# A change to a kernel

A Trainium2 kernel in Tile for eight cores. Each change is traced through the code before it is run; then its result is given, and at the end why.

## The reference

~~~python
import math
import jax, jax.numpy as jnp
from jax import lax
import numpy as np
D_MODEL = 1024
BATCH = 1
SEQ = 1024
DEPTH = 2
N_META = 16
BLOCK_Q = 128
N_A_LAYERS = DEPTH // 2
N_B_LAYERS = DEPTH - N_A_LAYERS
SB_HEADS = 16
SB_HEAD_DIM = D_MODEL // SB_HEADS
DIFF_HEADS = 8
DIFF_QK_DIM = D_MODEL // DIFF_HEADS // 2
DIFF_V_DIM = 2 * DIFF_QK_DIM
ROPE_DIM = DIFF_QK_DIM // 4
ROPE_THETA = 500000.0
D_FF = 4 * D_MODEL
EPS = 1e-6
kernel_name = "yoco_stickbreak_diffattn_hybrid"
def rmsnorm(x, g):
    xf = x.astype(jnp.float32)
    y = xf * lax.rsqrt(jnp.mean(xf * xf, axis=-1, keepdims=True) + EPS)
    return (y * g.astype(jnp.float32)).astype(x.dtype)
def rope_tables(T):
    inv_freq = jnp.power(ROPE_THETA, -jnp.arange(0, ROPE_DIM, 2, dtype=jnp.float32) / ROPE_DIM)
    ang = jnp.arange(T, dtype=jnp.float32)[:, None] * inv_freq[None, :]
    return jnp.cos(ang), jnp.sin(ang)
def apply_partial_rope(x, cos, sin):
    half = ROPE_DIM // 2
    x1 = x[..., :half]
    x2 = x[..., half:ROPE_DIM]
    c = cos[:, None, :]
    s = sin[:, None, :]
    return jnp.concatenate([x1 * c - x2 * s, x2 * c + x1 * s, x[..., ROPE_DIM:]], axis=-1)
def to_blocks(q):
    B, H, T, D = q.shape
    return q.reshape(B, H, T // BLOCK_Q, BLOCK_Q, D).transpose(2, 0, 1, 3, 4)
def from_blocks(o):
    NB, B, H, BQ, D = o.shape
    return o.transpose(1, 2, 0, 3, 4).reshape(B, H, NB * BQ, D)
def merge_heads(o):
    B, H, T, D = o.shape
    return o.transpose(0, 2, 1, 3).reshape(B, T, H * D)
def stick_breaking_attention(q, k, v):
    T = q.shape[2]
    scale = SB_HEAD_DIM ** -0.5
    kf = k.astype(jnp.float32)
    key_pos = jnp.arange(T)
    def one_block(args):
        qb, q0 = args
        z = jnp.einsum('bhqd,bhkd->bhqk', qb.astype(jnp.float32), kf) * scale
        q_pos = q0 + jnp.arange(BLOCK_Q)
        past = key_pos[None, :] < q_pos[:, None]
        log_keep = jnp.where(past, jax.nn.log_sigmoid(-z), 0.0)
        after = lax.cumsum(log_keep, axis=3, reverse=True) - log_keep
        w = jnp.where(past, jnp.exp(jax.nn.log_sigmoid(z) + after), 0.0)
        return jnp.einsum('bhqk,bhkd->bhqd', w.astype(v.dtype), v)
    starts = jnp.arange(T // BLOCK_Q) * BLOCK_Q
    return from_blocks(lax.map(one_block, (to_blocks(q), starts)))
def differential_attention(q1, q2, k1, k2, v, lam):
    T = q1.shape[2]
    scale = DIFF_QK_DIM ** -0.5
    k1f = k1.astype(jnp.float32)
    k2f = k2.astype(jnp.float32)
    key_pos = jnp.arange(T)
    def one_block(args):
        q1b, q2b, q0 = args
        q_pos = q0 + jnp.arange(BLOCK_Q)
        causal = key_pos[None, :] <= q_pos[:, None]
        def probs(qb, kk):
            s = jnp.einsum('bhqd,bhkd->bhqk', qb.astype(jnp.float32), kk) * scale
            return jax.nn.softmax(jnp.where(causal, s, -jnp.inf), axis=-1)
        w = probs(q1b, k1f) - lam * probs(q2b, k2f)
        return jnp.einsum('bhqk,bhkd->bhqd', w.astype(v.dtype), v)
    starts = jnp.arange(T // BLOCK_Q) * BLOCK_Q
    return from_blocks(lax.map(one_block, (to_blocks(q1), to_blocks(q2), starts)))
def squared_relu_mlp(x, g, w_in, w_out):
    h = rmsnorm(x, g)
    return jnp.square(jax.nn.relu(h @ w_in)) @ w_out
def setup_float32(seed: int = 0) -> dict:
    key = jax.random.key(0)
    ks = jax.random.split(key, 20)
    nrm = jax.random.normal
    f32 = jnp.float32
    def w(k, shape, fan_in):
        return nrm(k, shape, f32) * fan_in ** -0.5
    def gain(k, shape):
        return 1.0 + 0.05 * nrm(k, shape, f32)
    return {
        "x": nrm(ks[0], (BATCH, SEQ, D_MODEL), f32),
        "meta_tokens": nrm(ks[1], (N_META, D_MODEL), f32),
        "a_norm_g": gain(ks[2], (N_A_LAYERS, D_MODEL)),
        "a_w_qkv": w(ks[3], (N_A_LAYERS, D_MODEL, 3 * D_MODEL), D_MODEL),
        "a_w_o": w(ks[4], (N_A_LAYERS, D_MODEL, D_MODEL), D_MODEL),
        "kv_norm_g": gain(ks[5], (D_MODEL,)),
        "kv_w": w(ks[6], (D_MODEL, DIFF_HEADS * (2 * DIFF_QK_DIM + DIFF_V_DIM)), D_MODEL),
        "kv_k_norm_g": gain(ks[7], (2, DIFF_QK_DIM)),
        "b_norm_g": gain(ks[8], (N_B_LAYERS, D_MODEL)),
        "b_w_q": w(ks[9], (N_B_LAYERS, D_MODEL, DIFF_HEADS * 2 * DIFF_QK_DIM), D_MODEL),
        "b_q_norm_g": gain(ks[10], (N_B_LAYERS, 2, DIFF_QK_DIM)),
        "b_lambda": 0.1 * nrm(ks[11], (N_B_LAYERS, 4, DIFF_QK_DIM), f32),
        "b_subln_g": gain(ks[12], (N_B_LAYERS, DIFF_V_DIM)),
        "b_w_o": w(ks[13], (N_B_LAYERS, DIFF_HEADS * DIFF_V_DIM, D_MODEL), DIFF_HEADS * DIFF_V_DIM),
        "mlp_norm_g": gain(ks[14], (DEPTH, D_MODEL)),
        "mlp_w_in": w(ks[15], (DEPTH, D_MODEL, D_FF), D_MODEL),
        "mlp_w_out": w(ks[16], (DEPTH, D_FF, D_MODEL), D_FF),
    }
def reference_float32(x, meta_tokens, a_norm_g, a_w_qkv, a_w_o, kv_norm_g, kv_w, kv_k_norm_g,
              b_norm_g, b_w_q, b_q_norm_g, b_lambda, b_subln_g, b_w_o,
              mlp_norm_g, mlp_w_in, mlp_w_out):
    B, S, D = x.shape
    L = S + N_META
    pad = (-L) % BLOCK_Q
    meta = jnp.broadcast_to(meta_tokens.astype(x.dtype)[None], (B, N_META, D))
    h = jnp.concatenate([meta, x, jnp.zeros((B, pad, D), x.dtype)], axis=1)
    T = L + pad
    cos, sin = rope_tables(T)
    shared = None
    for layer in range(DEPTH):
        if layer < N_A_LAYERS:
            i = layer
            hn = rmsnorm(h, a_norm_g[i])
            qkv = (hn @ a_w_qkv[i]).reshape(B, T, 3, SB_HEADS, SB_HEAD_DIM)
            q = qkv[:, :, 0].transpose(0, 2, 1, 3)
            k = qkv[:, :, 1].transpose(0, 2, 1, 3)
            v = qkv[:, :, 2].transpose(0, 2, 1, 3)
            o = stick_breaking_attention(q, k, v)
            h = h + merge_heads(o) @ a_w_o[i]
        else:
            j = layer - N_A_LAYERS
            if shared is None:
                kvn = rmsnorm(h, kv_norm_g)
                kv = kvn @ kv_w
                kk = kv[..., :DIFF_HEADS * 2 * DIFF_QK_DIM].reshape(B, T, DIFF_HEADS, 2, DIFF_QK_DIM)
                k1 = apply_partial_rope(rmsnorm(kk[..., 0, :], kv_k_norm_g[0]), cos, sin)
                k2 = apply_partial_rope(rmsnorm(kk[..., 1, :], kv_k_norm_g[1]), cos, sin)
                vv = kv[..., DIFF_HEADS * 2 * DIFF_QK_DIM:].reshape(B, T, DIFF_HEADS, DIFF_V_DIM)
                shared = (k1.transpose(0, 2, 1, 3), k2.transpose(0, 2, 1, 3), vv.transpose(0, 2, 1, 3))
            k1, k2, vv = shared
            lam_init = 0.8 - 0.6 * math.exp(-0.3 * layer)
            lp = b_lambda[j].astype(jnp.float32)
            lam = jnp.exp(jnp.sum(lp[0] * lp[1])) - jnp.exp(jnp.sum(lp[2] * lp[3])) + lam_init
            hn = rmsnorm(h, b_norm_g[j])
            qq = (hn @ b_w_q[j]).reshape(B, T, DIFF_HEADS, 2, DIFF_QK_DIM)
            q1 = apply_partial_rope(rmsnorm(qq[..., 0, :], b_q_norm_g[j, 0]), cos, sin)
            q2 = apply_partial_rope(rmsnorm(qq[..., 1, :], b_q_norm_g[j, 1]), cos, sin)
            o = differential_attention(q1.transpose(0, 2, 1, 3), q2.transpose(0, 2, 1, 3), k1, k2, vv, lam)
            o = rmsnorm(o, b_subln_g[j]) * (1.0 - lam_init)
            h = h + merge_heads(o).astype(h.dtype) @ b_w_o[j]
        h = h + squared_relu_mlp(h, mlp_norm_g[layer], mlp_w_in[layer], mlp_w_out[layer])
    return h[:, N_META:N_META + S]
_drawn_inputs = setup_float32
def setup_float32(seed=0):
    import zlib
    import numpy as np
    out = dict(_drawn_inputs(seed))
    spreads = {}
    factors = {'kv_k_norm_g': 5.485, 'b_norm_g': 6.253, 'b_q_norm_g': 4.932, 'b_subln_g': 3.261}
    for name, (base, spread) in spreads.items():
        noise = np.random.default_rng([zlib.crc32(name.encode()), seed]).standard_normal(out[name].shape)
        drawn = base * np.exp(spread * noise) if base else spread * noise
        out[name] = __import__('jax').numpy.asarray(drawn.astype(out[name].dtype))
    for name, factor in factors.items():
        out[name] = (out[name] * factor).astype(out[name].dtype)
    return out
def setup_inputs():
    return {k: jnp.asarray(v).astype(jnp.bfloat16) for k, v in setup_float32(0).items()}
def reference(**inputs):
    out = reference_float32(**{k: v.astype(jnp.float32) for k, v in inputs.items()})
    return jax.tree.map(lambda v: v.astype(jnp.bfloat16), out)
~~~

## The kernel

This version passes the check below. Parts that the changes do not touch are left out, as marked.

~~~python
import math
from contextlib import ExitStack
import numpy as np
import ml_dtypes
import concourse.bass as bass
from concourse import mybir
D = 1024
NM = 16
LAM_INIT = 0.8 - 0.6 * math.exp(-0.3)
EPS = 1e-6
CORES = ("core_a", "core_b", "hbm")
GROUPS = [list(range(8))]
STARTS = [0, 272, 528, 784]
SIZES = [272, 256, 256, 256]
# ... lines 15 to 60 left out
def kernel(tc, ins, outs):
    nc = tc.nc
    F32, F16, BF = mybir.dt.float32, mybir.dt.float16, mybir.dt.bfloat16
# ... lines 64 to 67 left out
    x = ins["x"]
    f16np, b16np = _consts()
    cf_d = nc.inline_tensor(f16np, name="cf16")
    cb_d = nc.inline_tensor(b16np, name="cb16")
    with ExitStack() as st:
        wp = st.enter_context(tc.sbuf_pool(name="wp", bufs=1))
        sp = st.enter_context(tc.sbuf_pool(name="sp", bufs=2))
        ps = st.enter_context(tc.psum_pool(name="ps", bufs=2))
        ET = mybir.EngineType
        st.enter_context(tc.manual_schedule(engines={ET.PE, ET.Activation, ET.DVE, ET.SP, ET.Pool}))
        cur = ["x"]
        def O(e, d, after=(), pub=None, acq=None, rel=None, flex=None, pre=0.0, post=0.0):
            return dict(e=e, d=d, after=after, pub=pub, acq=acq, rel=rel, flex=flex, pre=pre, post=post)
        def T(fn, ops=(), deps=(), pub=None):
            return dict(fn=fn, ops=list(ops), deps=list(deps), pub=pub)
        def mmt(cols):
            return cols / 1950.0
# ... lines 85 to 88 left out
        def evac(n, after, rel, pub=None):
            return O("X", 0, after=after, rel=rel, pub=pub, flex=(a1t(n), d1(n)))
        eng = ["act"]
        def bank(shape, dt, nm):
            return ps.tile(shape, dt, name=nm + "_" + cur[0], tag="mm", bufs=3)
        def mm_psum():
            return bank([128, 512], F32, "mm")
        nc.scalar.preload_act_table_set("natural_log_exp_and_others")
        cf = wp.tile([128, f16np.shape[1]], F16, name="cf")
        cb = wp.tile([128, b16np.shape[1]], BF, name="cb")
        NF = 7 * 128
        idf, tri, nones, triM, nM0, nM1, rot = (cf[:, 128 * j : 128 * j + 128] for j in range(7))
# ... lines 101 to 106 stand in the diff
            n_pace[0] += 1
        def gvec(ap, n, name):
            t = wp.tile([128, n], BF, name=name + "b")
            with nc.allow_non_contiguous_dma("gain"):
                nc.sync.dma_start(out=t[:], in_=ap)
# ... lines 112 to 130 stand in the diff
            nc.sync.dma_start(out=xr[32 * c : 32 * c + 32, :], in_=x[0, bass.ds(pid * 32 + 256 * c, 32), :])
        load_w3(wqkv, 2, ins["a_w_qkv"][0, :, bass.ds(pid * 128 + 2048, 128)])
        nc.sync.dma_start(out=cb[:], in_=cb_d[:, :])
        nc.sync.dma_start(out=mr[:], in_=ins["meta_tokens"][bass.ds(pid * 2, 2), :])
        wo, win, wout = [], [], []
        for l in range(2):
            wo.append(wp.tile([128, D], BF, name="wo%d" % l))
            win.append(wp.tile([128, 8, 512], BF, name="win%d" % l))
            wout.append(wp.tile([128, 4, D], BF, name="wout%d" % l))
        def load_win(l):
            for q in range(4):
                nc.sync.dma_start(
                    out=win[l][:, 2 * q : 2 * q + 2],
                    in_=ins["mlp_w_in"][l, 256 * q : 256 * q + 256].rearrange("(c p) f -> p c f", p=128),
                )
        def load_wout(l):
            for q in range(4):
                nc.sync.dma_start(out=wout[l][:, q], in_=ins["mlp_w_out"][l, 128 * q : 128 * q + 128, :])
        eps_t = wp.tile([128, 1], F32, name="eps_t")
        nc.vector.memset(eps_t[:], EPS)
        ga32 = wp.tile([128, 8], F32, name="ga32")
        ln8_t = wp.tile([128, 1], F32, name="ln8_t")
        nc.vector.memset(ln8_t[:], -math.log(8.0))
        OFF = [0, 34, 66, 98]
        RS = [34, 32, 32, 32]
        hA = wp.tile([128, 8, 130], F32, name="hA")
        yTs = {}
        def hview(c, l):
            o = OFF[c] + (2 if c == 0 and l == 1 else 0)
            return hA[:, :, o : OFF[c] + RS[c]]
# ... lines 161 to 163 left out
        def rstd_rows(rows_ap, n, nm, on_dve):
            ss = sp.tile([128, 1], F32, name="ss" + nm, tag="ss", bufs=4)
            if on_dve:
                junk = sp.tile([128, D], BF, name="junk" + nm, tag="wq")
                nc.vector.scalar_tensor_tensor(junk[:n], rows_ap, 1.0, rows_ap, ALU.mult, ALU.mult, accum_out=ss[:n])
            else:
                junk = sp.tile([128, D], BF, name="junk" + nm, tag="wTB")
                nc.scalar.activation(junk[:n], rows_ap, ACT.Square, accum_out=ss[:n])
            return ss
        def rstd_rows2(ss, n, nm):
            lnv = sp.tile([128, 1], F32, name="lnv" + nm, tag="lnv", bufs=4)
            nc.scalar.activation(lnv[:n], ss[:n], ACT.Ln, bias=eps_t[:n], scale=1.0 / D)
            rs = sp.tile([128, 1], F32, name="rs" + nm, tag="rs0", bufs=4)
            nc.scalar.activation(rs[:n], lnv[:n], ACT.Exp, scale=-0.5)
            return rs
        def stage0():
            cur[0] = "stage0"
            warm = mm_psum()
            for _ in range(10):
# ... lines 183 to 203 stand in the diff
            ss = rstd_rows(xr[:], 128, "o", False)
            rs = rstd_rows2(ss, 128, "o")
            xn = own["xn"] = sp.tile([128, D], F16, name="xno", tag="xn", bufs=2)
            nc.vector.tensor_scalar(xn[:], xr[:], rs[:], None, ALU.mult)
        def own2():
            cur[0] = "own"
            pt = bank([128, 8, 128], F16, "pt")
            for d in range(8):
                nc.tensor.transpose(pt[:, d, :], own["xn"][:, 128 * d : 128 * d + 128], idf)
            gab = ga[:].unsqueeze(2)
            for c in range(1, 4):
                y = sp.tile([128, 8, 32], F16, name="y%d" % c, tag="y%d" % c, bufs=1)
                yT = sp.tile([128, 8, 8, 32], F16, name="yT%d" % c, tag="yT%d" % c, bufs=1)
                with tc.collective(replica_groups=GROUPS, shared_outs=[yT[:]], sems=1, stream="c%d" % c) as cc:
                    nc.vector.tensor_tensor(y[:], pt[:, :, 32 * c : 32 * c + 32], gab.broadcast_to([128, 8, 32]), ALU.mult)
                    (recv,) = cc.sems
                    inc = cc.remote_dma_broadcast_einops(yT[:], y[:], remote_sem=recv, repeat="R p c r -> S p c R r")
                    cc.wait_inc(recv, inc, acquire=[yT[:]])
                yTs[c] = yT[:].rearrange("p c R r -> p c (R r)")
            pace(y[0:1, 0, 0:16])
        def stage0b():
            cur[0] = "stage0b"
            pt = bank([128, 8, 128], BF, "pth")
            pm = bank([128, 8, 2], BF, "ptmh")
            for d in range(8):
                nc.tensor.transpose(pm[:, d, :], mr[:, 128 * d : 128 * d + 128], idb[:2, :2])
                nc.tensor.transpose(pt[:, d, :], xr[:, 128 * d : 128 * d + 128], idb)
            nc.vector.tensor_copy(hA[:, :, 0:2], pm[:])
            nc.vector.tensor_copy(hA[:, :, 2:130], pt[:])
        qT = wp.tile([128, 1040], F16, name="qT")
        kP = wp.tile([128, 2, 1040], F16, name="kP")
        vP = wp.tile([128, 9, 256], F16, name="vP")
        kM = wp.tile([128, 128], F16, name="kM")
        vM = wp.tile([128, 128], F16, name="vM")
        xM = wp.tile([128, 8, 48], F16, name="xM")
        nc.vector.memset(kM[:], 0.0)
# ... lines 240 to 248 stand in the diff
            if c:
                o = KT[t][0] - STARTS[c]
                return yTs[c][:, d, o : o + 128]
            if layer[0] == 0:
                return yTs[0][:, d, KT[t][0] : KT[t][0] + KT[t][1]]
            return yP[0][:, d, KT[t][0] : KT[t][0] + KT[t][1]]
        yP = [None]
        layer = [0]
        def in_order():
            layer[0] = 1
            yP[0] = sp.tile([128, 8, 272], F16, name="yP", tag="yP", bufs=1)
            v = yTs[0].rearrange("p c (R r) -> p c R r", r=34)
            nc.vector.tensor_copy(yP[0][:, :, 0:16].rearrange("p c (R r) -> p c R r", R=8), v[:, :, :, 0:2])
            nc.vector.tensor_copy(yP[0][:, :, 16:272].rearrange("p c (R r) -> p c R r", R=8), v[:, :, :, 2:34])
        def qkvA(c):
            P, n = STARTS[c], SIZES[c]
            L = []
            PS = {}
            def half(j):
                def f():
                    cur[0] = "qkvA_%d" % c
# ... lines 270 to 272 left out
                return T(f, [O('P', mmt(4 * n), ["x%d" % c], acq='mm')])
            def proj(j):
                xT = yTs[c]
                p = PS.pop(j)
                for d in range(4, 8):
                    nc.tensor.matmul(p[:, :n], wqkv[:, j, d], xT[:, d, :], start=False, stop=d == 7)
# ... lines 279 to 281 left out
            def fq():
                cur[0] = "qkvA_%d" % c
                for o, w, src in proj(0):
                    nc.vector.tensor_scalar(dst(qT[:, o : o + w], src), src, 0.125, None, ALU.mult)
            def fk():
                cur[0] = "qkvA_%d" % c
# ... lines 288 to 335 left out
        def a1(i):
# ... lines 337 to 340 left out
            S = ps.tile([128, 512], F32, name="S_" + cur[0], tag="S", bufs=4)
# ... lines 342 to 346 left out
            else:
                lo = max(kp - P, 0)
# ... lines 349 to 370 left out
        def a3(i):
# ... lines 372 to 374 left out
            S, w, lo, s = v["S"], v["w"], v["lo"], v["sp"]
# ... lines 376 to 407 left out
        def a4(i):
# ... lines 409 to 411 left out
            n, w, lo = SIZES[c], v["w"], v["lo"]
# ... lines 413 to 417 left out
            if t == 0:
                nc.tensor.matmul(acc_o[:, :n], vM[:], v["wT"][:, :n], start=False, stop=True, skip_group_check=True)
                oT = sp.tile([128, 272], F16, name="oT", tag="oT", bufs=2)
# ... lines 421 to 483 left out
        def rows(c, l):
# ... lines 485 to 491 left out
        def reduce_scatter(c, h, rsrc, w):
            rdst = sp.tile([128, w], F16, name="rdst%d" % c, tag="rdst%d" % (c if h == 0 else 0), bufs=1)
            with tc.collective(replica_groups=GROUPS, shared_outs=[rdst[:]], shared_ins=[rsrc[:]], sems=1, stream="c%d" % c) as cc:
                (recv,) = cc.sems
                inc = cc.remote_dma_broadcast_einops(
                    rdst[:], rsrc[:], remote_sem=recv, reduce="R p S f -> S p f", op=ALU.add
# ... lines 498 to 500 left out
        def norm_gather(c, l, g, name):
# ... lines 502 to 515 left out
            def n2():
# ... lines 517 to 519 left out
                with tc.collective(replica_groups=GROUPS, shared_outs=[yT[:]], sems=1, stream="c%d" % c) as cc:
# ... lines 521 to 523 left out
                    lnv = sp.tile([128, 34], F32, name="lnr", tag="lnr")
# ... lines 525 to 529 left out
                    inc = cc.remote_dma_broadcast_einops(yT[:], y[:], remote_sem=recv, repeat="R p c r -> S p c R r")
# ... lines 531 to 541 left out
        def out_tiles(c, l, name, cost, mm, first, kk):
# ... lines 543 to 545 left out
            L = []
# ... lines 547 to 549 left out
            def f(g):
                def pre():
                    cur[0] = name
                    P2[g] = mm_psum()
                    mm(P2[g][:, :n], g * per)
                def fn():
                    cur[0] = name
                    h, q = divmod(g * per, dh)
                    if q == 0:
                        rsrcs[c] = sp.tile([128, 8, dh * r], F16, name="rsrc%d" % c, tag="rsrc%d" % (c if h == 0 else 0), bufs=1)
                    if cost < 0.3 or per == 1:
                        p = mm_psum()
                        for b in range(per):
                            mm(p[:, b * n : b * n + n], g * per + b)
                    else:
                        p = P2.pop(g)
                        mm(p[:, n : 2 * n], g * per + 1)
                    dst = rsrcs[c][:].rearrange("p S (c r) -> p c S r", c=dh)[:, q : q + per]
                    src = p[:, : per * n].rearrange("p (c S r) -> p c S r", c=per, S=8)
# ... lines 569 to 574 left out
                return pre, fn
            for g in range(8 // per):
                pre, fn = f(g)
                dep = first if g == 0 else []
                work = mmt(n * kk)
                if cost >= 0.3 and per == 2:
                    L.append(T(pre, [O('P', work, dep, acq='mm')]))
                    ops = [O('P', work), evac(2 * n, [0], 'mm')]
                else:
                    ops = [O('P', per * work, dep, acq='mm'), evac(per * n, [0], 'mm')]
                h, q = divmod(g * per, dh)
                if q + per == dh:
                    ops += rs_ops(2, [1], "rs_" + name + "_h" * (h < nh - 1), 2.95 / nh)
                L.append(T(fn, ops))
            return L
        def proj_o(c, l):
# ... lines 591 to 597 stand in the diff
            hids = {}
            PS = {}
            def fin0(m):
                def fn():
                    cur[0] = "mlp%d_%d" % (l, c)
                    PS[m] = mm_psum()
                    for d in range(4):
                        nc.tensor.matmul(PS[m][:, :n], win[l][:, d, 128 * m : 128 * m + 128], yTs[c][:, d, :], start=d == 0, stop=False)
                return fn
            def fin1(m):
                def fn():
                    cur[0] = "mlp%d_%d" % (l, c)
                    if m == 0:
                        hids[0] = sp.tile([128, 4, 272], F16, name="hid", tag="hid")
                    p = PS.pop(m)
                    for d in range(4, 8):
                        nc.tensor.matmul(p[:, :n], win[l][:, d, 128 * m : 128 * m + 128], yTs[c][:, d, :], start=False, stop=d == 7)
                    rl = sp.tile([128, 272], F16, name="rl", tag="rl", bufs=3)
                    if eng[0] == "act":
                        nc.scalar.activation(rl[:, :n], p[:, :n], ACT.Relu)
                    else:
                        nc.vector.tensor_scalar(rl[:, :n], p[:, :n], 0.0, None, ALU.max)
                    nc.vector.tensor_tensor(hids[0][:, m, :n], rl[:, :n], rl[:, :n], ALU.mult)
# ... lines 621 to 633 stand in the diff
        nc.gpsimd.memset(qB[64:128, 0, :], 0.0)
        nc.gpsimd.memset(qB[0:64, 1, :], 0.0)
        WB = {}
        def normrope(c, j):
            P, n = (16, 256) if c == 0 and j == 2 else (STARTS[c], SIZES[c])
            v = {}
            def f0():
                cur[0] = "qkvB_%d" % c
                v["p"] = mm_psum()
                for d in range(4):
                    rhs = yTs[c][:, d, :] if c or j == 0 else perm(yTs[c][:, d, :])[1]
                    nc.tensor.matmul(v["p"][:, :n], WB["w"][:, j, d], rhs, start=d == 0, stop=False)
            def f1():
                cur[0] = "qkvB_%d" % c
                g2 = gl["q2" if j == 2 else "k2"]
                p = v["p"]
                for d in range(4, 8):
                    rhs = yTs[c][:, d, :] if c or j == 0 else perm(yTs[c][:, d, :])[1]
                    nc.tensor.matmul(p[:, :n], WB["w"][:, j, d], rhs, start=False, stop=d == 7)
                qg = sp.tile([128, 272], F16, name="qg", tag="qg")
                sq = sp.tile([128, 272], BF, name="sq2", tag="sq2")
                if c or j:
                    parts = [(qg[:, :n], sq[:, :n], p[:, :n])]
                else:
                    m, xx = perm(p[:, :n])
                    parts = [
                        tuple(a[:, lo:hi].rearrange("p (R r) -> p R r", R=8) for a in (qg, sq)) + (v_,)
                        for lo, hi, v_ in ((0, 16, m), (16, 272, xx))
                    ]
                for dq, ds_, src in parts:
                    nc.vector.tensor_scalar(dq, src, g2[:], None, ALU.mult)
                    nc.scalar.activation(ds_, src, ACT.Square)
                v["qg"], v["sq"] = qg, sq
            def f2():
                cur[0] = "qkvB_%d" % c
# ... lines 669 to 673 left out
                lnv = sp.tile([128, 272], F32, name="lnq", tag="lnq")
                nc.scalar.activation(lnv[:, :n], pm[:, :n], ACT.Ln, bias=eps_t[:])
                if j == 2:
                    nc.scalar.activation(lnv[:, :n], lnv[:, :n], ACT.Exp, scale=-0.5, bias=ln8_t[:])
                else:
                    nc.scalar.activation(lnv[:, :n], lnv[:, :n], ACT.Exp, scale=-0.5)
                nc.vector.tensor_tensor(qg[:, :n], qg[:, :n], cos[:, P : P + n], ALU.mult)
                t2 = sp.tile([128, 272], F16, name="t2", tag="t2")
                nc.vector.tensor_tensor(t2[:, :n], pr[:, :n], sin[:, P : P + n], ALU.mult)
                t3 = sp.tile([128, 272], F32, name="t3", tag="t3", bufs=1)
                nc.vector.tensor_tensor(t3[:, :n], qg[:, :n], t2[:, :n], ALU.add)
                if j == 2:
                    for s in range(2):
                        h = slice(64 * s, 64 * s + 64)
                        nc.vector.tensor_tensor(qB[h, s, P : P + n], t3[h, :n], lnv[h, :n], ALU.mult)
                else:
                    nc.vector.tensor_tensor(kB[:, P : P + n], t3[:, :n], lnv[:, :n], ALU.mult)
# ... lines 691 to 697 stand in the diff
                    O('A', a1t(n) + 0.09, [1], rel='mm'), O('A', a1t(n) + 0.04 + 0.09 * (j == 2), [2]),
                    O('V', 0.2), O('V', d1(n), [0], rel='mm'), O('V', d1(n), [5]),
                    O('V', d1(n) * (2 if j == 2 else 1), [3, 6], pub="kq%d_%d" % (j, c)),
                ]),
            )
        def qkvB(c):
            P = STARTS[c]
            k0, k1, k2 = normrope(c, 0)
            q0, q1, q2 = normrope(c, 2)
            def fv(t):
                def fn():
                    cur[0] = "qkvB_%d" % c
                    kp, kn = KT[t]
                    pv = mm_psum()
                    for d in range(8):
                        nc.tensor.matmul(pv[:kn, :128], vcols(c, d, t), WB["w"][:, 1, d], start=d == 0, stop=d == 7)
                    nc.vector.tensor_copy(vB[:kn, t, :], pv[:kn, :128])
                return T(fn, [O('P', mmt(1024), ["yPb"] if c == 0 else [], acq='mm'), O('V', 0.2, [0], pub="vB%d" % t, rel='mm')])
            vs = [fv(t) for t in CT[c]]
            return [k0, k1, q0, q1, k2] + ([T(in_order, [O('V', 0.75, pub="yPb")])] if c == 0 else []) + vs[:1] + [q2] + vs[1:]
        nlam = wp.tile([128, 1], F32, name="nlam")
        gsl = wp.tile([128, 1], F32, name="gsl")
        def attnB(c):
            P, n = STARTS[c], SIZES[c]
            V = {0: {}, 1: {}}
            box = {}
            def b1(u):
                def fn():
                    cur[0] = "attnB_%d" % c
                    v = V[u]
# ... lines 728 to 732 left out
                    while hi > 0:
                        lo = max(0, hi - 512)
                        pieces.append((lo, hi))
                        hi = lo
                    Ssb = sp.tile([128, 2, 1040], F32, name="Ssb", tag="Ssb", bufs=2)
                    mx = sp.tile([128, 2, 4], F32, name="mx", tag="mx")
                    for ip, (lo, hi) in enumerate(pieces):
                        w = hi - lo
                        for s in range(2):
                            S = ps.tile([128, 512], F32, name="S_" + cur[0], tag="S", bufs=4)
# ... lines 743 to 750 left out
                    pt = sp.tile([128, 2, 1040], F16, name="pt16", tag="pt16")
                    ds = sp.tile([128, 2], F32, name="ds", tag="ds")
# ... lines 753 to 759 left out
                while hi > 0:
                    lo = max(0, hi - 512)
# ... lines 762 to 769 left out
            def b3(u):
                def fn():
                    v = V[u]
                    pt, ds, nk = v["pt"], v["ds"], v["nk"]
# ... lines 774 to 777 left out
                    wq = sp.tile([128, 1040], F16, name="wq", tag="wq")
                    nc.vector.tensor_tensor(wq[:, :nk], pt[:, 0, :nk], pt[:, 1, :nk], ALU.add)
                    dg = sp.tile([128, 128], F16, name="dg", tag="dg")
# ... lines 781 to 783 left out
            def b4(u):
                t = 2 * c + u
                L = []
                def grp(js):
                    def fn():
                        cur[0] = "attnB_%d" % c
                        v = V[u]
                        wq, dg = v["wq"], v["dg"]
# ... lines 792 to 836 left out
            def b7():
# ... lines 838 to 841 left out
                lnv = sp.tile([128, 256], F32, name="lno", tag="lnq")
                nc.scalar.activation(lnv[:], pm[:, :256], ACT.Ln, bias=eps_t[:])
                nc.scalar.activation(lnv[:], lnv[:], ACT.Exp, scale=-0.5)
                oT = sp.tile([128, 272], F16, name="oT", tag="oT", bufs=2)
                nc.vector.scalar_tensor_tensor(oT[:, :256], acc_o[:, :256], gsl[:], lnv[:], ALU.mult, ALU.mult)
                oTs[c] = oT
            return [b1(0), b1(1), b3(0)] + b4(0) + [b3(1), b5(0)] + b4(1) + [b5(1), T(b6, [O('A', a1t(256), ["ob%d1" % c], pub="sqo%d" % c)]), T(b7, [
                O('P', mmt(256), ["sqo%d" % c], acq='mm'), O('A', a1t(256) + 0.09, [0], rel='mm'), O('A', a1t(256) + 0.04, [1]),
                O('V', 0.4, [2], rel='acc', pub="oT1_%d" % c),
            ])]
        def finish(c):
# ... lines 853 to 855 left out
            L = []
            def part(h):
                v = {}
                def n1():
                    rdst = rd.pop((c, h))
                    hb = v["hb"] = sp.tile([128, dh, 32], BF, name="hb", tag="hb", bufs=2)
                    nc.vector.tensor_tensor(hb[:], hview(c, 1)[:, dh * h : dh * h + dh], rdst[:].rearrange("p (c r) -> p c r", c=dh), ALU.add)
                def fn():
                    cur[0] = "finish_%d" % c
                    hb = v["hb"]
                    fd = sp.tile([32 * na, 8, 256], BF, name="fd", tag="yT%d" % (c if h == 0 else 0), bufs=1)
                    with tc.collective(replica_groups=GROUPS, shared_outs=[fd[:]], sems=1, stream="c%d" % (c if h == 0 else 0)) as cc:
                        pt = bank([32 * na, 2, 128], BF, "ptf")
                        for a in range(na):
                            for b in range(2):
                                nc.tensor.transpose(pt[32 * a : 32 * a + 32, b, :], hb[:, 2 * a + b, :], idb)
                        fin = sp.tile([32 * na, 256], BF, name="fin", tag="finr", bufs=2)
                        nc.vector.tensor_copy(fin[:], pt[:].rearrange("p c f -> p (c f)"))
                        (recv,) = cc.sems
                        inc = cc.remote_dma_broadcast_einops(fd[:], fin[:], remote_sem=recv, repeat="R p f -> S p R f")
                        cc.wait_inc(recv, inc, acquire=[fd[:]])
                    for a in range(na):
                        f0 = 512 * h + 256 * a
                        dst = out[0, 256 * c : 256 * c + 256, f0 : f0 + 256].rearrange("(R r) f -> r R f", R=8)
                        nc.sync.dma_start(out=dst, in_=fd[32 * a : 32 * a + 32])
                k = "%d%d" % (c, h)
                return [
                    T(n1, [O('V', d1(256 // nh), ["rs_mlp1_%d" % c + "_h" * (h < nh - 1)], pub="hb" + k)], ["fin%d0" % (c - 1)] if c else []),
                    T(fn, [O('P', 0.9 / nh, ["hb" + k], acq='mm'), O('V', 0.25, [0], rel='mm')]
                      + [O('G', 0.1, [1]), O('D', 1.5 / nh, [2], pre=0.4, post=0.35), O('D', 1.6 / nh, [3], pre=1.4, post=1.5, pub="fin" + k)]),
                ]
            for h in range(nh):
                L += part(h)
# ... lines 889 to 900 stand in the diff
            gl["q2"] = gvec(ins["b_q_norm_g"][0].rearrange("s (d o) -> (s d) o", o=1), 1, "gq2")
            gl["sub"] = gvec(ins["b_subln_g"][0].rearrange("(d o) -> d o", o=1), 1, "gsub")
# ... lines 903 to 914 stand in the diff
                nc.vector.tensor_tensor(w[:, j], w[:, j].bitcast(BF), g[:].unsqueeze(2).broadcast_to([128, 8, 128]), ALU.mult)
            return T(fn, [O("V", 1.14, ["wkvl"], pub="wkv" if j == 2 else None)])
        def loads2():
            load_win(1)
            load_wout(1)
        def lam():
            lpr = wp.tile([128, 2, 64], F32, name="lpr")
            l4 = gl["lam"][:].rearrange("p (a b) d -> p a b d", b=2)
            nc.vector.tensor_tensor(lpr[:], l4[:, :, 0, :], l4[:, :, 1, :], ALU.mult)
            lsm = wp.tile([128, 2], F32, name="lsm")
            nc.vector.tensor_reduce(lsm[:], lpr[:], axis=AX.X, op=ALU.add)
            lex = wp.tile([128, 2], F32, name="lex")
            nc.scalar.activation(lex[:], lsm[:], ACT.Exp)
            nc.vector.tensor_tensor(nlam[:], lex[:, 1:2], lex[:, 0:1], ALU.subtract)
            nc.vector.tensor_scalar(nlam[:], nlam[:], -LAM_INIT, None, ALU.add)
            nc.vector.tensor_scalar(gsl[:], gl["sub"][:], 1.0 - LAM_INIT, None, ALU.mult)
        streams = []
        def add(prio, L, deps=(), pub=None):
            L[0]["deps"] = L[0]["deps"] + list(deps)
            if pub is not None:
                L[-1]["pub"] = pub
            streams.append((prio, L))
        stage0()
        for c in range(4):
            add(10 + c if c else 7, qkvA(c), ["qkvA%d" % (c - 1)] if c else [], pub="qkvA%d" % c)
        add(8, [a_iter(i) for i in range(-3, NI + 1)])
        add(9.5, [T(stage0b, [O('P', 1.2, acq='mm'), O('P', 0.2, acq='mm'), O('V', 0.1, [1], rel='mm'), O('V', 1.13, [0], rel='mm')], pub="h")], ["own"])
        add(9, [
            T(own1, [O('A', 1.05, ["xr"]), O('A', 0.2, [0]), O('A', 0.12, [1]), O('V', 0.4, [2], pub="xno")]),
# ... lines 944 to 955 stand in the diff
            add(60 + c, qkvB(c), ["qkvB%d" % (c - 1)] * (c > 0), pub="qkvB" + k)
            add(25, attnB(c), ["qkvB%d" % c] + ["aB%d" % (c - 1)] * (c > 0))
            add(6, proj_o(c, 1))
            add(5, norm_gather(c, 1, lambda: gm[1][:], "c" + k))
            add(80 + c, mlp(c, 1), ["rs_mlp1_%d" % (c - 1)] * (c > 0))
# ... lines 961 to 971 stand in the diff
            pos = [0] * len(streams)
            done = set()
            order = []
            def sim(th):
                if any(d not in done for d in th["deps"]):
                    return None
                c2, t2, res, idle = {}, {}, [], 0.0
                g2, f2 = {}, {}
                start0 = None
                ch = None
                for o in th["ops"]:
                    ready = 0.0
                    for a in o["after"]:
# ... lines 985 to 993 left out
                        ready = max(ready, tm + (0.0 if e == "D" or e == oe == "P" else 0.13 if e == oe else LAT))
                    e, d = o["e"], o["d"]
                    if e == "X":
                        fa = max(ready, c2.get("A", clk["A"])) + o["flex"][0]
                        fv = max(ready, c2.get("V", clk["V"])) + o["flex"][1]
                        e, d = ("A", o["flex"][0]) if fa <= fv else ("V", o["flex"][1])
                        ch = "act" if e == "A" else "dve"
                    p = o["acq"]
# ... lines 1002 to 1057 left out
~~~

## The check

Each version is built for the chip and then run in the instruction-level simulator with its race detector on. The run must end, and the outputs must be finite and agree with the reference within bounds. A version can fail by a data race, a semaphore race, a deadlock, NaN or inf, wrong values, a read of memory that it has not written, or a refusal by the build. The simulator fills memory that was never written with NaN and refuses most reads of bytes that still belong to an earlier tile. Tile gives a tile its slot at its first write; tiles of one tag take their slots in the order in which the code first writes them, while other ready work may be reordered; a deadlock over slots is found when the kernel is built.

## Change 1, to the kernel above

~~~diff
--- before.py
+++ after.py
@@ -101,6 +101,7 @@
         cos, sin = cf[:, NF : NF + 1040], cf[:, NF + 1040 : NF + 2080]
         idb, maskA, maskM, maskB, on1024, on128, blk = (cb[:, 128 * j : 128 * j + 128] for j in range(7))
         scr = nc.dram_tensor("scr", [8, 16], F16)
+        scr32 = nc.dram_tensor("scr32", [4, 64], F32)
         n_pace = [0]
         def pace(ap):
             nc.sync.dma_start(out=scr[n_pace[0] : n_pace[0] + 1, :], in_=ap)
@@ -112,19 +113,19 @@
             return t
         def load_w3(dst, j, ap):
             nc.sync.dma_start(out=dst[:, j], in_=ap.rearrange("(c p) f -> p c f", p=128))
-        nc.scalar.dma_start(out=cf[:, 0:NF], in_=cf_d[:, 0:NF])
         x0 = sp.tile([128, 2, D], BF, name="x0", tag="Ssb")
         mrow = sp.tile([16, D], BF, name="mrow", tag="Ssb")
         for t in range(2):
             nc.sync.dma_start(out=x0[:, t], in_=x[0, 128 * t : 128 * t + 128, :])
         nc.sync.dma_start(out=mrow[:], in_=ins["meta_tokens"][:, :])
+        nc.sync.dma_start(out=cf[:, 0:NF], in_=cf_d[:, 0:NF])
         pid = nc.sync.partition_id()
         xr = wp.tile([128, D], BF, name="xr")
         mr = wp.tile([2, D], BF, name="mr")
         wqkv = wp.tile([128, 3, 8, 128], BF, name="wqkv", tag="wqkv")
         ga = wp.tile([128, 8], BF, name="gab")
         with nc.allow_non_contiguous_dma("gain"):
-            nc.scalar.dma_start(out=ga[:], in_=ins["a_norm_g"][0].rearrange("(c p) -> p c", p=128))
+            nc.sync.dma_start(out=ga[:], in_=ins["a_norm_g"][0].rearrange("(c p) -> p c", p=128))
         load_w3(wqkv, 0, ins["a_w_qkv"][0, :, bass.ds(pid * 128, 128)])
         load_w3(wqkv, 1, ins["a_w_qkv"][0, :, bass.ds(pid * 128 + 1024, 128)])
         for c in range(4):
@@ -183,21 +184,38 @@
                 nc.tensor.matmul(warm[:], kM[:], vP[:].rearrange("p t f -> p (t f)")[:, 0:512], start=True, stop=True)
             xT = sp.tile([128, 8, 272], F16, name="xT0", tag="yT0", bufs=1)
             rows = [(x0[:, 0], 128, 16), (x0[:, 1], 128, 144), (mrow[:], 16, 0)]
-            ss = [rstd_rows(ap, n, "r%d" % j, j == 1) for j, (ap, n, o) in enumerate(rows)]
+            ss = sp.tile([128, 3], F32, name="ss3", tag="ss3", bufs=1)
+            nc.gpsimd.memset(ss[:], 1.0)
+            for j, (ap, n, o) in enumerate(rows):
+                junk = sp.tile([128, D], BF, name="junk%d" % j, tag="wq" if j == 1 else "wTB")
+                if j == 1:
+                    nc.vector.scalar_tensor_tensor(junk[:n], ap, 1.0, ap, ALU.mult, ALU.mult, accum_out=ss[:n, j : j + 1])
+                else:
+                    nc.scalar.activation(junk[:n], ap, ACT.Square, accum_out=ss[:n, j : j + 1])
+            nc.vector.tensor_copy(ga32[:], ga[:])
+            lnv = sp.tile([128, 3], F32, name="lnv3", tag="lnv3", bufs=1)
+            nc.scalar.activation(lnv[:], ss[:], ACT.Ln, bias=eps_t[:], scale=1.0 / D)
+            rs = sp.tile([128, 3], F32, name="rs3", tag="rs3", bufs=1)
+            nc.scalar.activation(rs[:], lnv[:], ACT.Exp, scale=-0.5)
             gab = ga[:].unsqueeze(2)
-            pts = []
-            for j in (0, 2, 1):
-                ap, n, o = rows[j]
-                rs = rstd_rows2(ss[j], n, "r%d" % j)
-                xn = sp.tile([128, D], F16, name="xn%d" % j, tag="xn", bufs=2)
-                nc.vector.tensor_scalar(xn[:n], ap, rs[:n], None, ALU.mult)
-                pt = bank([128, 8, 128], F16, "pt%d" % j)
-                for d in range(8):
-                    nc.tensor.transpose(pt[:, d, :n], xn[:n, 128 * d : 128 * d + 128], idf[:n, :n])
-                lo = 3 if j == 1 else 0
-                nc.vector.tensor_tensor(xT[:, lo:, o : o + n], pt[:, lo:, :n], gab[:, lo:].broadcast_to([128, 8 - lo, n]), ALU.mult)
-                for d in range(lo):
-                    nc.scalar.activation(xT[:, d, o : o + n], pt[:, d, :n], ACT.Copy, scale=ga32[:, d : d + 1])
+            for j, (ap, n, o) in enumerate(rows):
+                dg = sp.tile([128, 128], F16, name="dgx%d" % j, tag="dgx", bufs=3)
+                nc.vector.tensor_scalar(dg[:n, :n], idf[:n, :n], rs[:n, j : j + 1], None, ALU.mult)
+                for h in range(2):
+                    if j == 2:
+                        pt = bank([128, 4, 128], F32, "ptx")
+                    else:
+                        pt = ps.tile([128, 4, 128], F32, name="ptx_" + cur[0], tag="S", bufs=4)
+                    for d in range(4):
+                        e = 4 * h + d
+                        nc.tensor.matmul(pt[:, d, :n], ap[:, 128 * e : 128 * e + 128], dg[:n, :n], start=True, stop=True, skip_group_check=True)
+                    if j == 0 and h == 1:
+                        for d in range(4):
+                            nc.scalar.activation(xT[:, 4 + d, o : o + n], pt[:, d, :n], ACT.Copy, scale=ga32[:, 4 + d : 5 + d])
+                    else:
+                        nc.vector.tensor_tensor(
+                            xT[:, 4 * h : 4 * h + 4, o : o + n], pt[:, :, :n], gab[:, 4 * h : 4 * h + 4].broadcast_to([128, 4, n]), ALU.mult
+                        )
             yTs[0] = xT[:]
         own = {}
         def own1():
@@ -240,9 +258,8 @@
         nc.vector.memset(vP[:], 0.0)
         nc.vector.memset(kP[64:128, 0, :], 0.0)
         nc.vector.memset(kP[0:64, 1, :], 0.0)
-        nc.vector.tensor_copy(ga32[:], ga[:])
-        nc.vector.memset(vM[:], 0.0)
-        nc.vector.memset(xM[:], 0.0)
+        nc.gpsimd.memset(vM[:], 0.0)
+        nc.gpsimd.memset(xM[:], 0.0)
         KT = [(0, 16)] + [(16 + 128 * i, 128) for i in range(8)]
         CT = [[0, 1, 2], [3, 4], [5, 6], [7, 8]]
         def vcols(c, d, t):
@@ -591,7 +608,7 @@
             n = 8 * rows(c, l)
             def mm(p, d):
                 nc.tensor.matmul(p, wo[l][:, 128 * d : 128 * d + 128], oTs[c][:, :n], start=True, stop=True)
-            return out_tiles(c, l, "proj%d_%d" % (l, c), 0.135, mm, ["oT%d_%d" % (l, c), "wo%d" % l], 1)
+            return out_tiles(c, l, "proj%d_%d" % (l, c), 0.135, mm, ["oT%d_%d" % (l, c), ("ld0", "ld6")[l]], 1)
         def mlp(c, l):
             n = 8 * rows(c, l)
             L = []
@@ -621,13 +638,13 @@
                 return fn
             for m in range(4):
                 L += [
-                    T(fin0(m), [O('P', mmt(4 * n), ["y" + "ac"[l] + str(c), "win%d" % l], acq='mm')]),
+                    T(fin0(m), [O('P', mmt(4 * n), ["y" + "ac"[l] + str(c), ("ld0", "ld6")[l]], acq='mm')]),
                     T(fin1(m), [O('P', mmt(4 * n)), evac(n, [0], 'mm'), O('V', 0.2, [1], pub="hid%d_%d" % (l, c) if m == 3 else None)]),
                 ]
             def mm(p, d):
                 for m in range(4):
                     nc.tensor.matmul(p, wout[l][:, m, 128 * d : 128 * d + 128], hids[0][:, m, :n], start=m == 0, stop=m == 3)
-            return L + out_tiles(c, l, "mlp%d_%d" % (l, c), 0.54, mm, ["hid%d_%d" % (l, c), "wout%d" % l], 4)
+            return L + out_tiles(c, l, "mlp%d_%d" % (l, c), 0.54, mm, ["hid%d_%d" % (l, c), ("ld1", "ld7")[l]], 4)
         kB = wp.tile([128, 1040], F16, name="kB")
         vB = wp.tile([128, 9, 128], F16, name="vB")
         qB = wp.tile([128, 2, 1040], F16, name="qB")
@@ -691,7 +708,7 @@
             k = "%d_%d" % (j, c)
             x2 = 0.07 if c == 0 and j == 0 else 0.0
             return (
-                T(f0, [O('P', mmt(4 * n), ["yb%d" % c, "wkv"], acq='mm')]),
+                T(f0, [O('P', mmt(4 * n), ["yb%d" % c, "wkv", "ld2", "ld3"], acq='mm')]),
                 T(f1, [O('P', mmt(4 * n)), O('V', d1(n) + 0.06 + x2, [0], pub="qg" + k), O('A', a1t(n) + x2, [1], pub="sq" + k, rel='mm')]),
                 T(f2, [
                     O('P', mmt(n), ["qg" + k], acq='mm'), O('P', mmt(n), ["sq" + k], acq='mm'),
@@ -889,12 +906,18 @@
             return L
         gm = [None, None]
         gl = {}
-        def loads0():
+        def loads_a():
             nc.sync.dma_start(out=wo[0][:], in_=ins["a_w_o"][0])
             gm[0] = gvec(ins["mlp_norm_g"][0].rearrange("(c p) -> p c", p=128), 8, "gm0")
             load_win(0)
+        def loads_b():
+            pace(kP[0:1, 0, 272:288])
             load_wout(0)
+        def loads_c():
+            pace_h(0)
             nc.sync.dma_start(out=cf[:, NF:], in_=cf_d[:, NF:])
+        def loads_d():
+            pace(kP[0:1, 0, 784:800])
             gl["kv"] = gvec(ins["kv_norm_g"].rearrange("(c p) -> p c", p=128), 8, "gkv")
             gl["b"] = gvec(ins["b_norm_g"][0].rearrange("(c p) -> p c", p=128), 8, "gb")
             gl["k2"] = gvec(ins["kv_k_norm_g"].rearrange("s (d o) -> (s d) o", o=1), 1, "gk2")
@@ -903,12 +926,23 @@
             gm[1] = gvec(ins["mlp_norm_g"][1].rearrange("(c p) -> p c", p=128), 8, "gm1")
             gl["lam"] = wp.tile([128, 4, 64], BF, name="lamt")
             nc.sync.dma_start(out=gl["lam"][:], in_=ins["b_lambda"][0:1].broadcast_to([128, 4, 64]))
-        def loads1():
-            w = WB["w"] = wp.tile([128, 3, 8, 128], F16, name="wkv")
-            load_w3(w.bitcast(BF) if 0 else w[:].bitcast(BF), 0, ins["kv_w"][:, bass.ds(pid * 128, 128)])
-            load_w3(w[:].bitcast(BF), 1, ins["kv_w"][:, bass.ds(pid * 128 + 1024, 128)])
-            load_w3(w[:].bitcast(BF), 2, ins["b_w_q"][0])
+        def pace_h(c):
+            nc.sync.dma_start(out=scr32[c : c + 1, 4 * n_pace[0] : 4 * n_pace[0] + 4], in_=hA[0:1, 0, OFF[c] : OFF[c] + 4])
+            n_pace[0] += 1
+        def loads_e():
+            WB["w"] = wp.tile([128, 3, 8, 128], F16, name="wkv")
+            w = WB["w"][:].bitcast(BF)
+            pace_h(1)
+            for j in range(2):
+                load_w3(w, j, ins["kv_w"][:, bass.ds(pid * 128 + 1024 * j, 128)])
+            load_w3(w, 2, ins["b_w_q"][0])
+        def loads_f():
+            pace_h(2)
             nc.sync.dma_start(out=wo[1][:], in_=ins["b_w_o"][0])
+            load_win(1)
+        def loads_g():
+            pace_h(0)
+            load_wout(1)
         def fold(j):
             def fn():
                 w, g = WB["w"], gl["b" if j == 2 else "kv"]
@@ -944,12 +978,20 @@
             T(own2, [O('P', 0.8, ["xno"], acq='mm'), O('V', 0.34, [0])] + ag_ops(2, [1], "x1") + [O('V', 0.34)] + ag_ops(5, [4], "x2")
               + [O('V', 0.34, rel='mm')] + ag_ops(8, [7], "x3"), pub="own"),
         ])
-        add(0, [T(loads0), T(loads1), T(loads2, pub="l2")], ["own"])
-        add(1, [fold(0), fold(1), fold(2)], ["rs_proj0_1", "l2"])
-        add(1, [T(lam, [O('V', 0.5)], pub="lam")], ["oT0_3", "l2"])
+        add(8.5, [
+            T(loads_a, [O('D', 4.4, ["x3"], pre=2.2, post=0.8, pub="ld0")]),
+            T(loads_b, [O('D', 3.2, ["k1"], pre=2.2, post=0.8, pub="ld1")]),
+            T(loads_d, [O('D', 2.2, ["k3"], pre=2.2, post=0.8, pub="ld3")]),
+            T(loads_c, [O('D', 1.65, ["sqa0"], pre=2.2, post=0.8, pub="ld2")]),
+            T(loads_e, [O('D', 4.4, ["sqa1"], pre=2.2, post=0.8, pub="wkvl")]),
+            T(loads_f, [O('D', 4.0, ["sqa2"], pre=2.2, post=0.8, pub="ld6")]),
+            T(loads_g, [O('D', 3.2, ["sqb0"], pre=2.2, post=0.8, pub="ld7")]),
+        ])
+        add(1, [fold(0), fold(1), fold(2)], ["wkvl"])
+        add(1, [T(lam, [O('V', 0.5)], pub="lam")], ["oT0_3", "ld3"])
         for c in range(4):
             k = "%d" % c
-            add(6, proj_o(c, 0), ["l2"])
+            add(6, proj_o(c, 0))
             add(5, norm_gather(c, 0, lambda: gm[0][:], "a" + k))
             add(50 + c, mlp(c, 0), ["rs_mlp0_%d" % (c - 1)] * (c > 0))
             add(5, norm_gather(c, 0, None, "b" + k))
@@ -961,11 +1003,9 @@
             add(6.5, finish(c))
         LAT = 0.16
         BUFS = {"mm": 3, "S": 4, "acc": 1}
-        X0 = {"x0": (7.8, "D"), "xr": (7.4, "D")}
-        X0.update({"wo0": (18.0, "D"), "win0": (23.0, "D"), "wout0": (26.0, "D"), "wkvl": (33.0, "D")})
-        X0.update({"wo1": (34.0, "D"), "win1": (38.0, "D"), "wout1": (41.0, "D")})
+        X0 = {"x0": (8.2, "D"), "xr": (8.6, "D")}
         def plan():
-            clk = {"P": 7.8, "A": 7.8, "V": 7.8, "G": 5.0, "D": 9.5}
+            clk = {"P": 8.0, "A": 7.8, "V": 8.2, "G": 5.0, "D": 10.5}
             tags = dict(X0)
             got = {p: 0 for p in BUFS}
             freed = {p: [] for p in BUFS}
~~~

### Trace

1. The hunks in order.
- `scr32` [4, 64] F32 in DRAM is added.
- The loads of `cf[:, 0:NF]` and `ga` move from the scalar queue to the sync queue.
- `stage0`: one `ss` [128, 3], one Ln, one Exp. The transposes become matmuls against `dg` (tag "dgx", 3 slots) into F32 tiles of tags "S" and "mm". The `ga32` copy moves here.
- The memsets of `vM` and `xM` move to GpSimd.
- `proj_o`, `mlp` and `normrope` wait on plan names ld0, ld1, ld2, ld3, ld6, ld7.
- `loads0/1/2` become `loads_a..g`, with `pace` and `pace_h` reading `kP` and `hA`.
- The stream list, the deps of `fold`, `lam` and `proj_o`, `X0` and `clk` change.

2. Statistics. `nc.gpsimd.memset(ss[:], 1.0)` writes all of [128, 3]. Then j=0 fills `ss[:128, 0]`, j=1 fills `ss[:128, 1]`, j=2 fills `ss[:16, 2]`. Does Ln read unwritten rows 16..127 of column 2? They hold 1.0, and ln(1/1024 + 1e-6) is finite. All of these are tile accesses, so Tile orders the memset first. A nonzero seed under `accum_out` could matter only if the result were added to the destination. The Trainium skill, "VectorE: DVE Perf Modes", describes the accumulator output as a separate read instruction whose output is the destination, which is a write of the sum over the 1.0.

3. The diagonal matmul. lhsT is `ap[:, 128e : 128e+128]`, [n, 128] BF. rhs is `dg[:n, :n]`, F16. Then out[f, r] = x[r, f] · rs[r], the normalised transpose, shape [128, n], matching `pt[:, d, :n]`. The pairing of BF stationary with F16 moving has the same form as `matmul(p[:, :n], wqkv[:, j, d], xT[:, d, :])`, and the output is F32 in PSUM, the legal form. rs is near 1, so F16 holds it to about 5e-4.

4. Banks. [128, 4, 128] F32 is 2048 bytes, one bank. Four matmuls with `start=True` go to columns 0, 128, 256, 384. The Trainium skill, "PSUM — Partial Sum Buffer", says the first-matmul flag clears the bits of the bank, not the data. No matmul here accumulates, so d=0's data survives d=1..3. Tag "S" takes j=0 h=0,1 and j=1 h=0,1: four tiles in four slots. Tag "mm" holds `warm` plus j=2 h=0,1: three in three. Neither tag grows past one bank per slot. Each `pt` has one reader engine: ScalarE for j=0, h=1, VectorE otherwise.

5. Coverage of `xT`. Columns 16:144 (j=0), 144:272 (j=1), 0:16 (j=2), each with chunks 0..3 and 4..7. All 8 × 272 are written. `ga32` is copied in `stage0` before the Copy with `scale=ga32[:, 4+d : 5+d]` reads it. The junk tiles j=0 and j=2 use two "wTB" slots in turn.

6. The memsets on GpSimd target SBUF tiles `vM` and `xM`, which is legal; their later writers and readers are tracked on the tiles.

7. The counter `n_pace`. `own2` calls `pace` with 0, leaving 1. `loads_a` waits on "x3", which `own2` publishes. Stream order is a, b, d, c, e, f, g. `loads_b` writes `scr[1]`, `loads_d` writes `scr[2]`. `loads_c` writes `scr32[0, 12:16]`, `loads_e` `scr32[1, 16:20]`, `loads_f` `scr32[2, 20:24]`, `loads_g` `scr32[0, 24:28]`. All lie inside [8, 16] and [4, 64], and no two overlap. Sources and destinations agree in dtype: F16 to F16, F32 to F32.

8. What the paced DMAs read. `kP[0:1, 0, 272:288]` is partition 0, half 0, which the memsets skip (`kP[64:128, 0, :]`, `kP[0:64, 1, :]`). It needs `fk` of chunk 1, tied by "k1"; 784:800 needs chunk 3, tied by "k3". `hA[0:1, 0, OFF[c] : OFF[c]+4]` is written by `stage0b`, and `pace_h` follows "sqa0", which comes after a residual update that reads `hA`. The lines that publish k1, k3, sqa and sqb, and the way `sim` treats an unpublished op name, are left out.

9. Names used before they exist. `norm_gather(c, 0, lambda: gm[0][:])` needs `loads_a`; it follows `proj_o(c, 0)`, whose first op waits on "ld0". `wout[0]` readers wait on "ld1", `cos`/`sin` readers on "ld2" through `normrope` f0, `wo[1]` and `win[1]` on "ld6", `wout[1]` on "ld7". `fold` reads `gl["kv"]`, `gl["b"]` from `loads_d`, which precedes `loads_e` in the same stream.

10. The dependency of `fold`. The line is now `add(1, [fold(0), fold(1), fold(2)], ["wkvl"])`. `add` puts this into `L[0]["deps"]`. `sim` opens with `if any(d not in done for d in th["deps"]): return None`. So "wkvl" must enter `done`. Who publishes it? `O('D', 4.4, ["sqa1"], ..., pub="wkvl")`, a pub of an op, while `T(loads_e, ...)` has no pub of its own. `lam` has the same form with "ld3". Do op pubs reach `done`? The old deps "l2", "own" and "qkvA%d" are task pubs. But the passing code also has `["oT0_3", ...]`, `"rs_proj0_1"`, `"rs_mlp1_%d"` and `"fin%d0"` as task deps. "fin"+k is printed as an op pub in `finish`, `O('D', ..., pub="fin" + k)`, and is used as a task dep in `T(n1, ..., ["fin%d0" % (c - 1)])`. That pair shows op pubs reach `done`, so the suspicion closes.

11. Cycles in the plan. ld0 needs x3. k1 and k3 need only the first gathers and `wqkv`. sqa0..2 need `proj_o`, hence ld0. sqb0 needs `mlp(0, 0)`, hence ld0 and ld1, both earlier in the stream. ld6 needs sqa2, and its users are layer 1. No name waits on a later member of its own stream.

12. Blocking on the sync queue. Each `pace` stalls the queue until its source is written. The plan emits it after the producer, and the engine queues follow emission order, so each wait points backwards. `loads_g` reads `hA` chunk 0 after "sqb0"; a later write of that range waits for this read, which depends on nothing later. The output DMAs of `finish` come after all loads. The removed "l2" dep on `proj_o(c, 0)` only held emission order, and steps 9 and 11 show that order is kept. One question remains: `gm[1]` and `gl["lam"]` come from `loads_d`, and their users follow "ld3" or layer 1.

13. Weighing. No printed line gives a certain fault. The riskiest new access is the full read `nc.scalar.activation(lnv[:], ss[:], ACT.Ln, ...)` over rows that j=2 leaves alone, closed by `nc.gpsimd.memset(ss[:], 1.0)`. Next come the paced reads of `kP`, closed by "k1" and "k3", whose publishers are left out. A planner or slot deadlock from the new order remains possible but is not shown. The version is expected to pass.

Verdict before the run: it passes the check (chance of passing: 72 in 100).

### Result

The version passed the check.

## Why change 1 passed

A near version produced NaN or inf:

~~~text
concourse.bass_interp.WorkerFailure: Worker process crashed during simulation: 5 (exit code 1)
Worker 5 raised bass_rust.NonfiniteError: hA_141 has 1 nonfinite elements, 6.25%
~~~

From that version to this one:

~~~diff
--- before.py
+++ after.py
@@ -102,4 +102,5 @@
         idb, maskA, maskM, maskB, on1024, on128, blk = (cb[:, 128 * j : 128 * j + 128] for j in range(7))
         scr = nc.dram_tensor("scr", [8, 16], F16)
+        scr32 = nc.dram_tensor("scr32", [4, 64], F32)
         n_pace = [0]
         def pace(ap):
@@ -927,5 +928,6 @@
             nc.sync.dma_start(out=gl["lam"][:], in_=ins["b_lambda"][0:1].broadcast_to([128, 4, 64]))
         def pace_h(c):
-            pace(hA[0:1, 0, OFF[c] : OFF[c] + 8].bitcast(F16))
+            nc.sync.dma_start(out=scr32[c : c + 1, 4 * n_pace[0] : 4 * n_pace[0] + 4], in_=hA[0:1, 0, OFF[c] : OFF[c] + 4])
+            n_pace[0] += 1
         def loads_e():
             WB["w"] = wp.tile([128, 3, 8, 128], F16, name="wkv")
~~~

The exposed place is `pace_h`, a DMA out of the F32 tile `hA` that only paces the sync queue. The near version sent `hA[0:1, 0, OFF[c] : OFF[c] + 8].bitcast(F16)` through `pace`: 8 floats read as 16 halves. The message counts 1 nonfinite element of `hA_141`, 6.25%, which is 1 of 16.

The rule comes from the message: the simulator stops on a nonfinite element of `hA`, counted here over the 16-element F16 view. The low half of a finite F32 is mantissa bits; when the five that F16 takes as exponent are all ones, about 1 pattern in 32, it reads as inf or NaN. A high half needs a huge value for that, and `stage0b` copies BF values whose low halves are zero. So the element is likely a low half after a residual update, whose lines are left out. The message does not name which of the four `pace_h` calls failed.

The passing version copies `hA[0:1, 0, OFF[c] : OFF[c] + 4]` as F32 into `scr32 = nc.dram_tensor("scr32", [4, 64], F32)`, so finite values stay finite. With `n_pace[0]` at 3, 4, 5, 6 the columns run 12:16 to 24:28, inside 64. No printed line reads `scr`, so the bitcast copy is likely harmless on a chip (not run).

The trace in hindsight. Step 7 decided it: "F16 to F16, F32 to F32", with the counter at 1, 2, then columns 12:16, 16:20, 20:24, 24:28, all as recounted. It did not see that the F32 view keeps the read of `hA` finite, and step 13 ranked the `ss` read and the `kP` reads as riskiest. Steps 8, 11 and 12 rested on left-out publishers and planner lines; step 3 rested on a matmul of the passing code; step 2 cited a VectorE page while j=0 and j=2 run on ScalarE. The pass settles, for the simulator, that the plan builds without deadlock and that the paced reads find written bytes.

To carry over. When a change adds a dummy DMA that reads a live tile to pace a queue, check the dtype in which it views that tile. F32 data viewed as F16 can read as inf or NaN, and the simulator stops on it even when no printed line uses the copy.
